# A change to a kernel

A Trainium2 kernel in raw Bass. Each change is traced through the code before it is run; then its result is given, and at the end why.

## The inputs

From the reference program:

~~~python
D_MODEL = 1024
BATCH = 1
SEQ = 256
DEPTH = 2
N_HEADS = 8
HEAD_DIM = 64
ATTN_WIDTH = N_HEADS * HEAD_DIM
CONV_WIDTH = 512
CONV_K = 31
DILATED_GROUPS = ((128, 1), (512, 4), (2048, 16))
BLK = 128
ROPE_THETA = 10000.0
N_EXPERT_GROUPS = 4
EXPERTS_PER_GROUP = 8
N_EXPERTS = N_EXPERT_GROUPS * EXPERTS_PER_GROUP
EXPERT_FF = 512
TOP_K_IN_GROUP = 2
MOE_BLOCK = 128
PLE_DIM = 256
EPS = 1e-6
NEG_INF = -1e30
W_IN_SPLITS = (ATTN_WIDTH, 2 * ATTN_WIDTH, 3 * ATTN_WIDTH,
               3 * ATTN_WIDTH + CONV_WIDTH, 3 * ATTN_WIDTH + 2 * CONV_WIDTH,
               3 * ATTN_WIDTH + 2 * CONV_WIDTH + D_MODEL)
W_IN_COLS = 3 * ATTN_WIDTH + 2 * CONV_WIDTH + 2 * D_MODEL
DEPTH_2 = 1
D_RNN = 1344
LRU_BLOCKS = 4
LRU_BLOCK_W = D_RNN // LRU_BLOCKS
CONV_W = 4
LRU_C = 8.0
N_HEADS_2 = 16
N_KV_GROUPS = 4
HEADS_PER_GROUP = N_HEADS_2 // N_KV_GROUPS
CMP_BLOCK = 32
CMP_STRIDE = 16
SEL_BLOCK = 64
N_SELECT = 16
WINDOW = 512
PHI_HIDDEN = 256
Q_BLOCK = 32
SEL_FORCED = 1e4
def setup_inputs(seed=0):
    out = dict(first_inputs(seed))
    for name, value in second_inputs(seed + 1).items():
        if name != "x":
            out[name + "_2"] = value
    return out
def setup_inputs(seed=0):
    import zlib
    import numpy as np
    out = dict(_drawn_inputs(seed))
    spreads = {}
    factors = {'b_route_group': 2.852,
     'gate_a_b_2': 8.0,
     'gate_x_b_2': 4.384,
     'phi_k_pe_2': 8.0,
     'phi_v_pe_2': 3.797,
     'q_norm_2': 8.0,
     'kc_norm_2': 8.0,
     'ks_norm_2': 8.0,
     'kw_norm_2': 8.0}
    for name, (base, spread) in spreads.items():
        noise = np.random.default_rng([zlib.crc32(name.encode()), seed]).standard_normal(out[name].shape)
        drawn = base * np.exp(spread * noise) if base else spread * noise
        out[name] = __import__('jax').numpy.asarray(drawn.astype(out[name].dtype))
    for name, factor in factors.items():
        out[name] = (out[name] * factor).astype(out[name].dtype)
    return out
~~~

## The kernel

This version passes the check below. Parts that the changes do not touch are left out, as marked.

~~~python
from contextlib import ExitStack
import concourse.bass as bass
import numpy as np
from concourse import mybir
F32 = mybir.dt.float32
U32 = mybir.dt.uint32
ALU = mybir.AluOpType
ACT = mybir.ActivationFunctionType
AX_X = mybir.AxisListType.X
P = 128
T = 256
TT = T // P
D = 1024
DC = D // P
BANK = 512
BANKS = 8
EPS = 1e-6
NEG = -1e30
DEPTH = 2
HEADS, HD = 8, 64
AW = HEADS * HD
AC = AW // P
CW = 512
CC = CW // P
TAPS = 31
# ... lines 26 to 32 stand in the diff
DILATED = ((128, 1), (512, 4), (2048, 16))
RNN, RP = 1344, 112
RC = RNN // RP
RBLOCKS = 4
# ... lines 37 to 42 left out
NCMP = (T - CMP) // STRIDE + 1
# ... lines 44 to 55 left out
C_ID, C_MASK, C_COS, C_SIN, C_HEAD, C_IOTA, C_SEEN = 0, 128, 512, 768, 1024, 1152, 1160
C_SLOT = C_SEEN + TT * NCMP
C_UPTO = C_SLOT + SLOTS
C_ONE = C_UPTO + P
C_COLS = C_ONE + P
# ... lines 61 to 94 left out
        self.eng, self.sem, self.n = eng, sem, 0
# ... lines 96 to 105 left out
def first_block_layer(nc, ctx, dram, const, keep, layer):
    R = 6
    def sb(name, shape, dt=F32):
        return ctx.enter_context(nc.sbuf_tensor("l_" + name, shape, dt))
    sems = []
    def sem(name):
        sems.append(ctx.enter_context(nc.semaphore("l_" + name)))
        return sems[-1]
    xT, hT, sq, eps, ones = keep["xT"], keep["hT"], keep["sq"], keep["eps"], keep["ones"]
    ps = keep["ps"]
    ident = const[:, C_ID:C_ID + P]
    ring = sb("ring", [P, R, 4096])
# ... lines 118 to 137 left out
    S = sb("S", [P, 2, 3 * P])
    E = sb("E", [P, 2, 3 * P])
    PT = sb("PT", [P, 2, 3 * P])
# ... lines 141 to 146 left out
    gate = sb("gate", [P, TT, EXPERTS + 2])
    place = sb("place", [P, TT, EXPERTS + 2])
    gate_over = sb("gate_over", [P, TT, EXPERTS])
    most = sb("most", [1, 1], U32)
    silu = sb("silu", [P, FC, T])
    hid = qk[:, 0]
    htok = gates_ab[:, 0].rearrange("p (t c) n -> p t (c n)", t=TT)
# ... lines 154 to 166 stand in the diff
        col[n] = at
        at += dram[n].shape[-1] // P
    n_rows = at
    TAP0 = 48
    def param(name, c):
        return par[:, col[name] + c:col[name] + c + 1]
    def tap(c, k):
# ... lines 174 to 184 stand in the diff
            if stage in ("score", "probT", "o"):
                banks[stage, i] = {"score": i % 3, "probT": 3 + i % 3, "o": 6 + i % 2}[stage]
            else:
                banks[stage, i] = n % BANKS
                n += 1
    def bank(stage, i=0):
        return ps[banks[stage, i]]
    exp_bank = ps.__getitem__
    filled = {s: sem("filled_" + s) for s in stages}
    emptied = {s: sem("emptied_" + s) for s in stages}
    landed = [sem(f"landed{i}") for i in range(R)]
    params_in = sem("params_in")
    dve_steps, act_steps = sem("dve_steps"), sem("act_steps")
    squares = {n: sem("squares_" + n) for n in ("mix", "ffn", "ple")}
    normed = {n: sem("normed_" + n) for n in ("mix", "ffn", "ple")}
    centred, conv_act, rope_raw = sem("centred"), sem("conv_act"), sem("rope_raw")
    conv_out = sem("conv_out")
# ... lines 202 to 209 stand in the diff
        return lambda: dram[name][lay, :, c0:c0 + n].rearrange("a (c p) n -> p (a c) n", p=P)
    def w_all(name):
        return lambda: dram[name][lay].rearrange("a (c p) n -> p (a c) n", p=P)
    cu0, cg0 = 3 * AW, 3 * AW + CW
    ga0, gb0 = cg0 + CW, cg0 + CW + D
    stream = [
        (w_cols("w_in", cu0), "cu", 2), (w_cols("w_in", cg0), "cg", 2),
        (w_cols("w_in", 0), "q", 2), (w_cols("w_in", AW), "k", 2), (w_cols("w_in", 2 * AW), "v", 2),
        (w_cols("w_in", ga0), "ga", 2), (w_cols("w_in", ga0 + BANK), "ga", 4),
        (w_cols("w_in", gb0), "gb", 2), (w_cols("w_in", gb0 + BANK), "gb", 4),
        (w_all("w_attn_out"), "y_a", 4), (w_all("w_conv_out"), "y_b", 4),
# ... lines 221 to 238 stand in the diff
        return slice(2 * b, 2 * b + 2)
    def flat(x):
        return x.rearrange("p c n -> p (c n)")
    def squares_and_root(act, name):
        for h in range(2):
            nc.scalar.activation(sq[:, 4 * h:4 * h + 4, :], xT[:, 4 * h:4 * h + 4, :], ACT.Square).then_inc(squares[name], 1)
# ... lines 245 to 263 left out
    def mean(pe, claim, name, src, chunks_, sem_ready, stage, step=4):
# ... lines 265 to 270 left out
    def project(claim, i, stage, n0, src, kc, cols=4):
# ... lines 272 to 277 left out
                                          src[:, k, :], start=(k == 0), stop=(k == kc - 1))
            mm.then_inc(filled[stage], 1)
    def over_block():
# ... lines 281 to 300 stand in the diff
                    for f in range(FC):
                        pe.wait_ge(emptied["gate_up"], e * 4 + (f + 1))
                        for half in range(2):
                            for k in range(DC):
                                mm = nc.tensor.matmul(ps[f][:, half * T:(half + 1) * T], slot(over_slots[half])[:, k, f * P:(f + 1) * P],
                                                      hT[:, k, :], start=(k == 0), stop=(k == DC - 1))
                        mm.then_inc(filled["gate_up"], 1)
                    pe.wait_ge(landed[2], (e + 1) * 16)
                    pe.wait_ge(emptied["gate_up"], e * 4 + 8)
                    for t in range(TT):
                        for half in range(2):
                            n = 2 * t + half
                            pe.wait_ge(emptied["down"], e * 4 + (n + 1))
# ... lines 314 to 317 left out
                            mm.then_inc(filled["down"], 1)
                pe.wait_ge(emptied["down"], EXPERTS * 4 + 4)
                for b in range(4):
                    for m in range(2):
                        for t in range(TT):
                            c = 2 * b + m
                            mm = nc.tensor.transpose(bank("turn", b)[:, m * T + t * P:m * T + (t + 1) * P],
                                                     yacc[:, t, c * P:(c + 1) * P], ident)
                    mm.then_inc(filled["turn"], 1)
            @block.gpsimd
            def _(pool):
                nc.gpsimd.memset(yacc, 0.0).then_inc(zeroed, 1)
            @block.scalar
# ... lines 331 to 337 stand in the diff
                vec = nc.vector
                dve.wait_ge(zeroed, 1)
                with dve.Fori(0, EXPERTS) as e:
                    for f in range(FC):
                        dve.wait_ge(silu_ready, e * 4 + (f + 1))
                        vec.tensor_tensor(hid[:, f, :], ps[f][:, T:2 * T], silu[:, f], ALU.mult).then_inc(emptied["gate_up"], 1)
                    dve.wait_ge(emptied["down"], e * 4 + 4)
# ... lines 345 to 351 stand in the diff
                for b in range(4):
                    dve.wait_ge(filled["turn"], b + 1)
                    x = flat(xT[:, chunks(b), :])
                    vec.tensor_tensor(x, x, bank("turn", b)[:], ALU.add)
    def ple_block():
        with nc.Block(no_gpsimd_drain=True) as block:
            @block.tensor
            def _(pe):
                claim, _ = claimer(pe)
# ... lines 361 to 380 left out
            def _(act):
                for h in range(2):
                    nc.scalar.activation(sq[:, 4 * h:4 * h + 4, :], xT[:, 4 * h:4 * h + 4, :], ACT.Square).then_inc(squares["ple"], 1)
                act.wait_ge(filled["pT"], 1)
                nc.scalar.copy(pT[:].rearrange("p c n -> p (c n)"), bank("pT")[:]).then_inc(emptied["pT"], 1)
# ... lines 386 to 392 left out
            def _(dve):
                step = Chain(dve, dve_steps)
                vec = nc.vector
                for b in range(4):
                    dve.wait_ge(filled["ple"], b + 1)
                    vec.tensor_copy(flat(gates_ab[:, 0, chunks(b), :]), bank("ple", b)[:]).then_inc(emptied["ple"], 1)
# ... lines 399 to 407 left out
    with nc.Block(no_gpsimd_drain=True) as block:
        @block.sync
        def _(sp):
            at = 0
            for n in names:
                k = dram[n].shape[-1] // P
                sp.dma_start(rows[at:at + k, :], dram[n][lay].rearrange("a (c p) -> (a c) p", p=P)).then_inc(params_in, 16)
                at += k
            sp.dma_start(taprows[:], dram["w_dw"][lay].rearrange("a k c -> (a k) c")).then_inc(params_in, 16)
            sp.dma_start(wroute[:, :, 0:GROUPS], dram["w_route_group"][lay].rearrange("a (c p) n -> p (a c) n", p=P)).then_inc(params_in, 16)
            sp.dma_start(wroute[:, :, GROUPS:], dram["w_route_expert"][lay].rearrange("a (c p) n -> p (a c) n", p=P)).then_inc(params_in, 16)
            sp.dma_start(broute[:, 0:GROUPS], dram["b_route_group"][lay]).then_inc(params_in, 16)
            sp.dma_start(broute[:, GROUPS:], dram["b_route_expert"][lay]).then_inc(params_in, 16)
            sp.dma_start(ptok[:], dram["p"][lay, 0].rearrange("a (t p) n -> p (a t) n", p=P)).then_inc(params_in, 16)
            for i, (src, _, _) in enumerate(stream):
                if i >= R:
                    _, stage, n = stream[i - R]
# ... lines 425 to 442 stand in the diff
                sp.wait_ge(landed[(N1 + j) % R], 16 * ((N1 + j) // R + 1))
        @block.tensor
        def _(pe):
            claim, last_in = claimer(pe)
            def weights(i):
                pe.wait_ge(landed[i % R], 16 * (i // R + 1))
# ... lines 449 to 478 left out
            def prob_t(h):
# ... lines 480 to 484 left out
                nc.tensor.transpose(out[:, T:3 * P], e[:, T:3 * P], ident).then_inc(filled["probT"], 1)
# ... lines 486 to 524 left out
            for b in range(4):
                out = claim("htok", b)
                t, half = b // 2, b % 2
                for c in range(4):
                    mm = nc.tensor.transpose(out[:, c * P:(c + 1) * P], hT[:, 4 * half + c, t * P:(t + 1) * P], ident)
                mm.then_inc(filled["htok"], 1)
            out = claim("place", 0)
            pe.wait_ge(mask_ready, 1)
            upto, one = const[:, C_UPTO:C_UPTO + P], const[:, C_ONE:C_ONE + P]
            nc.tensor.matmul(out[:, 0:EXPERTS], upto, gate_over[:, 0, :], start=True, stop=True)
            nc.tensor.matmul(out[:, EXPERTS:2 * EXPERTS], one, gate_over[:, 0, :], start=True, stop=False)
            nc.tensor.matmul(out[:, EXPERTS:2 * EXPERTS], upto, gate_over[:, 1, :], start=False, stop=True)
            nc.tensor.matmul(out[0:1, 2 * EXPERTS:3 * EXPERTS], one[:, 0:1], gate_over[:, 0, :], start=True, stop=False)
            nc.tensor.matmul(out[0:1, 2 * EXPERTS:3 * EXPERTS], one[:, 0:1], gate_over[:, 1, :], start=False, stop=True)\
                .then_inc(filled["place"], 1)
# ... lines 540 to 602 stand in the diff
            squares_and_root(act, "mix")
            for b in range(2):
                act.wait_ge(filled["cg"], b + 1)
                nc.scalar.activation(sig[:, b], bank("cg", b)[:], ACT.Sigmoid).then_inc(emptied["cg"], 1)
            for n, stage in enumerate(("q", "k")):
                for b in range(2):
# ... lines 609 to 615 left out
                    nc.scalar.copy(raw[:, b], src[:]).then_inc(rope_raw, 1)
            for t in range(TT):
                act.wait_ge(filled["v"], t + 1)
                nc.scalar.copy(v[:, t], bank("v", t)[:]).then_inc(emptied["v"], 1)
# ... lines 620 to 624 left out
            for h in range(HEADS + 1):
# ... lines 626 to 634 left out
                if h >= 1:
# ... lines 636 to 639 left out
                    nc.scalar.copy(PT[:, g % 2], bank("probT", g)[:, 0:3 * P]).then_inc(emptied["probT"], 1)
                    if g % 2 and g >= 3:
                        c = g // 2 - 1
                        act.wait_ge(filled["o"], 2 * c + 2)
                        nc.scalar.copy(attn[:, c, :], bank("o", c)[:, 0:T]).then_inc(emptied["o"], 1)
            act.wait_ge(filled["o"], HEADS)
            nc.scalar.copy(attn[:, AC - 1, :], bank("o", AC - 1)[:, 0:T]).then_inc(emptied["o"], 1)
# ... lines 647 to 652 left out
            act.wait_ge(emptied["w_out"], 4)
            squares_and_root(act, "ffn")
            for b in range(4):
                act.wait_ge(filled["htok"], b + 1)
                nc.scalar.copy(htok[:, b // 2, b % 2 * BANK:(b % 2 + 1) * BANK], bank("htok", b)[:]).then_inc(emptied["htok"], 1)
            act.wait_ge(lmax_ready, 1)
            for t in range(TT):
                nc.scalar.activation(rt[:, t, 4:8], logit[:, t, 0:GROUPS], ACT.Exp, bias=rt[:, t, 0:1],
# ... lines 661 to 684 stand in the diff
            vec = nc.vector
            step(vec.memset(u[:, :, 0:TAPS - 1], 0.0))
            step(vec.memset(one_row[:], 1.0))
            step(vec.memset(gate[:, :, EXPERTS:], 0.0))
            step(vec.memset(place[:, :, EXPERTS:], 0.0))
# ... lines 690 to 701 left out
            def taps(cs):
                for k in range(TAPS):
                    for c in cs:
# ... lines 705 to 709 left out
                        else:
                            vec.scalar_tensor_tensor(conv[:, c, :], x, tap(c, k), conv[:, c, :], ALU.mult, ALU.add).then_inc(conv_out, 1)
                    if k < TAPS - 1:
                        step.settle()
            def rope(n, stage):
                for b in range(2):
# ... lines 716 to 721 left out
                    vec.tensor_tensor(qk[:, n, chunks(b), :], a, r, ALU.add).then_inc(emptied[stage], 1)
# ... lines 723 to 726 left out
            for h in range(HEADS + 1):
                if h < HEADS:
# ... lines 729 to 732 left out
                    vec.scalar_tensor_tensor(s, bank("score", h)[:, 0:3 * P], HD ** -0.5, const[:, C_MASK:C_MASK + 3 * P],
                                             ALU.mult, ALU.add).then_inc(emptied["score"], 1)
# ... lines 735 to 783 left out
            dve.wait_ge(emptied["w_out"], 4)
            normalise(dve, step, "ffn")
            dve.wait_ge(filled["route"], 1)
            vec.tensor_copy(flat(logit[:]), bank("route")[:, 0:TT * ROUTES]).then_inc(emptied["route"], 1)
# ... lines 788 to 826 left out
            each(lambda t: vec.tensor_scalar(rt[:, t, 40:48], iota, rt[:, t, 28:29], rt[:, t, 30:31], ALU.is_equal, ALU.mult))
            each(lambda t: vec.tensor_scalar(rt[:, t, 48:56], iota, rt[:, t, 29:30], rt[:, t, 31:32], ALU.is_equal, ALU.mult))
            step(vec.tensor_tensor(rt[:, :, 40:48], rt[:, :, 40:48], rt[:, :, 48:56], ALU.add))
            step.settle()
            for g in range(GROUPS):
# ... lines 832 to 838 stand in the diff
            dve.wait_ge(mask_ready, 1)
            dve.wait_ge(filled["place"], 1)
            upto = bank("place")[:, 0:TT * EXPERTS].rearrange("p (t e) -> p t e", t=TT)
            step(vec.tensor_tensor(placed, upto, gate_over[:], ALU.mult))
            step(vec.tensor_reduce(top[0:1, 0, 0, 0:1], bank("place")[0:1, 2 * EXPERTS:3 * EXPERTS], AX_X, ALU.max))
            step.settle()
# ... lines 845 to 875 stand in the diff
        over_block()
    nc.end_ifs()
    clear(nc, sems)
# ... lines 879 to 881 left out
def second_block(nc, ctx, dram, const, keep, bias_rows, out):
    R = 3
    def sb(name, shape, dt=F32):
        return ctx.enter_context(nc.sbuf_tensor("b_" + name, shape, dt))
    sems = []
    def sem(name):
        sems.append(ctx.enter_context(nc.semaphore("b_" + name)))
        return sems[-1]
    xT, hT, sq, eps, ones, ps = (keep[k] for k in ("xT", "hT", "sq", "eps", "ones", "ps"))
    ident = const[:, C_ID:C_ID + P]
    ring = sb("ring", [P, R, 4096])
# ... lines 893 to 912 left out
    S, E, PT = soft[:, 0], soft[:, 1], soft[:, 2]
# ... lines 914 to 940 left out
    def hidden(c, n=1):
        reg = (region_x, region_c, region_g)[c // 12]
        return reg[:, c % 12 * T:(c % 12 + n) * T]
# ... lines 944 to 951 left out
    col, at = {}, 0
# ... lines 953 to 957 left out
    rcol, at = {}, 0
# ... lines 959 to 971 left out
    for stage, count in stages.items():
# ... lines 973 to 978 left out
    def bank(stage, i=0):
        return ps[banks[stage, i]]
    filled = {s: sem("filled_" + s) for s in stages}
    emptied = {s: sem("emptied_" + s) for s in stages}
    landed = [sem(f"landed{i}") for i in range(R)]
# ... lines 984 to 993 left out
    stream = []
# ... lines 995 to 998 left out
    for name, stage in (("gate_a_w_2", "lru_r"), ("gate_x_w_2", "lru_i")):
# ... lines 1000 to 1010 left out
    for name, stage in (("phi_k_w1_2", "hid_k"), ("phi_v_w1_2", "hid_v")):
        stream.append((dram[name][0].rearrange("(c p) n -> p c n", p=P), stage, 1))
    for name, stage in (("proj_b_2", "y_b"), ("w_out_2", "w_out")):
# ... lines 1014 to 1019 left out
    S_OF, at = {}, 0
    for i, (_, stage, _) in enumerate(stream):
        S_OF.setdefault(stage, i)
    mlp_slots = sem("mlp_slots")
    def slot(i):
        p, c, n = stream[i][0].shape
        return ring[0:p, i % R, 0:c * n].rearrange(three, c=c)
    with nc.Block(no_gpsimd_drain=True) as block:
        @block.sync
        def _(sp):
# ... lines 1030 to 1053 left out
            for i, (src, stage, n) in enumerate(stream):
# ... lines 1055 to 1057 left out
                if i >= R:
                    _, before, m = stream[i - R]
# ... lines 1060 to 1070 left out
            for b in range(4):
                sp.wait_ge(emptied["mlp_out"], b + 1)
                t, half = b // 2, b % 2
# ... lines 1074 to 1077 left out
        def _(pe):
# ... lines 1079 to 1086 left out
            def weights(i):
                pe.wait_ge(landed[i % R], 16 * (i // R + 1))
                return slot(i)
# ... lines 1090 to 1094 left out
                    mm = nc.tensor.matmul(out[:, 0:T], ones["D"][:], sq[:, c, :], start=(c == 0), stop=(c == DC - 1))
# ... lines 1096 to 1287 left out
            for s in range(8):
                w = weights(S_OF["mlp_out"] + s)
                pe.wait_ge(squared, 2 * s + 2)
                for k in range(4):
                    for b in range(4):
                        t, half = b // 2, b % 2
# ... lines 1294 to 1296 left out
            for b in range(4):
                t, half = b // 2, b % 2
# ... lines 1299 to 1303 left out
        def _(act):
# ... lines 1305 to 1346 left out
            flat = lambda x: x.rearrange("p c n -> p (c n)")
# ... lines 1348 to 1430 left out
        def _(dve):
            step = Chain(dve, dve_steps)
            vec = nc.vector
            flat = lambda x: x.rearrange("p c n -> p (c n)")
# ... lines 1435 to 1516 left out
                vec.scalar_tensor_tensor(dst, dst, param(name.removesuffix("_") + "_norm_2"), rstd[:, 0:k],
                                         ALU.mult, ALU.mult).then_inc(normed[name], 1)
# ... lines 1519 to 1575 left out
            for i in range(N + 1):
                if i < N:
# ... lines 1578 to 1581 left out
                    vec.scalar_tensor_tensor(s, bank("score", i)[:, 0:3 * P], HD ** -0.5, bias3[:, i // 2, :],
                                             ALU.mult, ALU.add).then_inc(emptied["score"], 1)
# ... lines 1584 to 1587 left out
                if i >= 1:
# ... lines 1589 to 1595 left out
                    vec.tensor_scalar(E[:, g, P:], E[:, g, P:], ssum[:, g, 1:2], None, ALU.mult).then_inc(probs_ready, 1)
            for b in range(4):
# ... lines 1598 to 1603 left out
                vec.tensor_tensor(y, y, x, ALU.add).then_inc(emptied["y_b"], 1)
            for b in range(4):
                dve.wait_ge(filled["w_out"], b + 1)
                x = flat(xT[:, 2 * b:2 * b + 2, :])
                vec.tensor_tensor(x, x, bank("w_out", b)[:], ALU.add).then_inc(emptied["w_out"], 1)
            dve.wait_ge(emptied["w_out"], 4)
            normalise("mlp", "norm_mlp_2", hT)
            for b in range(16):
                dve.wait_ge(emptied["mlp_in"], b + 1)
                x = stat[:, b % 2]
# ... lines 1614 to 1621 stand in the diff
    "proj_a", "proj_b", "w_out", "norm_mlp", "w_mlp_in", "w_mlp_out")]
def build(nc, dram, table, far, near, out):
    with ExitStack() as ctx:
        def sb(name, shape, dt=F32):
            return ctx.enter_context(nc.sbuf_tensor(name, shape, dt))
        keep = dict(xT=sb("xT", [P, DC, T]), hT=sb("hT", [P, DC, T]), sq=sb("sq", [P, DC, T]), eps=sb("eps", [P, 1]),
                    ones=dict(D=sb("ones_d", [P, P]), C=sb("ones_c", [P, P])))
        keep["ps"] = [ctx.enter_context(nc.psum_tensor(f"ps{i}", [P, BANK], F32)) for i in range(BANKS)]
        const = sb("const", [P, C_COLS])
        ps, xT = keep["ps"], keep["xT"]
        with ExitStack() as pro:
            xtok = pro.enter_context(nc.sbuf_tensor("xtok", [P, TT, D], F32))
            loaded, turned, copied = (pro.enter_context(nc.semaphore(n)) for n in ("loaded", "turned", "copied"))
            with nc.Block(no_gpsimd_drain=True) as block:
                @block.sync
                def _(sp):
                    sp.dma_start(xtok[:], dram["x"][0].rearrange("(t p) n -> p t n", p=P)).then_inc(loaded, 16)
                    sp.dma_start(const[:], table).then_inc(loaded, 16)
                @block.tensor
                def _(pe):
# ... lines 1642 to 1650 left out
                def _(dve):
# ... lines 1652 to 1654 left out
                    for b in range(4):
                        dve.wait_ge(turned, b + 1)
                        nc.vector.tensor_copy(xT[:, 2 * b:2 * b + 2, :].rearrange("p c n -> p (c n)"), ps[b][:]).then_inc(copied, 1)
            clear(nc, (loaded, turned, copied))
        with ExitStack() as one:
            with nc.Fori(0, DEPTH) as layer:
# ... lines 1661 to 1666 stand in the diff
    nc = _bacc.Bacc("TRN2", target_bir_lowering=False, num_devices=1)
# ... lines 1668 to 1673 stand in the diff
        dram[name] = nc.dram_tensor(f"in_{name}", a.shape, mybir.dt.from_np(a.dtype), kind="ExternalInput").ap()
    out = nc.dram_tensor("out_0", (1, T, D), F32, kind="ExternalOutput").ap()
    build(nc, dram, dram["table"], dram["far"], dram["near"], out)
    r = _run(nc, [arrays], core_ids=[0])
    return r.results[0]["out_0"]
~~~

## The check

Each version is built for the chip and then run in the instruction-level simulator with its race detector on. The run must end, and the outputs must be finite and agree with the reference within bounds. A version can fail by a data race, a semaphore race, a deadlock, NaN or inf, wrong values, a read of memory that it has not written, or a refusal by the build. The simulator fills memory that was never written with NaN and refuses most reads of bytes that still belong to an earlier tile.

## Change 1, to the kernel above

~~~diff
--- before.py
+++ after.py
@@ -26,7 +26,10 @@
 GROUPS, PER_GROUP, FF = 4, 8, 512
 EXPERTS = GROUPS * PER_GROUP
 FC = FF // P
-SLOTS = 64
+SLOTS = 32
+QUAD = P // SLOTS
+QUADS = EXPERTS // QUAD
+QUAD_SLABS = DC + FC
 PLE = 256
 ROUTES = GROUPS + EXPERTS
 W_IN_COLS = 3 * AW + 2 * CW + 2 * D
@@ -154,13 +157,14 @@
     yacc = htok
     spare = gates_ab[:, 1].rearrange("p c n -> p (c n)")
     y_slots = spare[:, 0:D]
-    x_slots = sq[:].rearrange("p c n -> p (c n)")[:, 0:DC * 2 * SLOTS].rearrange("p (c j s) -> p c j s", c=DC, j=2)
-    pick = spare[:, 1536:1792].rearrange("p (t j s) -> p t j s", t=TT, j=2)
-    pick_gate = spare[:, 1792:2048].rearrange("p (t j s) -> p t j s", t=TT, j=2)
-    put = S[:, 0, 0:T]
-    zrow = E[0:1].rearrange("p a n -> p (a n)")
-    hid_slots = hid.rearrange("p c n -> p (c n)")[:, 0:FC * SLOTS]
-    silu_slots = silu[:].rearrange("p c n -> p (c n)")[:, 0:FC * SLOTS]
+    flat_sq = sq[:].rearrange("p c n -> p (c n)")
+    x_slots = [flat_sq[:, DC * P * i:DC * P * (i + 1)].rearrange("p (c s) -> p c s", c=DC) for i in range(2)]
+    pick = spare[:, 1024:1280].rearrange("p (t j s) -> p t j s", t=TT, j=QUAD)
+    pick_gate = spare[:, 1280:1536].rearrange("p (t j s) -> p t j s", t=TT, j=QUAD)
+    put = [S[:].rearrange("p a n -> p (a n)")[:, T * i:T * (i + 1)] for i in range(2)]
+    silu_slots = silu[:].rearrange("p c n -> p (c n)")[:, 0:FF]
+    hid_slots = silu[:].rearrange("p c n -> p (c n)")[:, FF:2 * FF]
+    hidT = hid.rearrange("p c n -> p (c n)")[:, 0:FC * P].rearrange("p (f s) -> p f s", f=FC)
     names = ("norm_mix", "b_dw", "ln_conv_g", "ln_conv_b", "b_conv_out", "norm_ffn", "norm_ple")
     col, at = {}, 0
     for n in names:
@@ -174,11 +178,11 @@
         return par[:, TAP0 + c * TAPS + k:TAP0 + c * TAPS + k + 1]
     stages = dict(params=1, mean_mix=1, cu=2, cg=2, q=2, k=2, v=2, ga=4, gb=4, score=HEADS, probT=HEADS,
                   o=AC, y_a=4, ln_mean=1, ln_var=1, y_b=4, w_out=4, mean_ffn=1, route=1,
-                  htok=4, place=1, slots_x=2, slots_gate=2, slots_up=2, slots_down=2, slots_put=1,
+                  htok=4, place=1,
                   gate_up=FC, down=4, turn=4, pT=1, ple=4, mean_ple=1, ple_gate=4)
     banks, n = {}, 0
     for stage, count in stages.items():
-        if stage in ("gate_up", "down") or stage.startswith("slots"):
+        if stage in ("gate_up", "down"):
             n = 0
             continue
         for i in range(count):
@@ -202,8 +206,10 @@
     ln_done = sem("ln_done")
     smax_ready, exps_ready, probs_ready = sem("smax_ready"), sem("exps_ready"), sem("probs_ready")
     silu_ready = sem("silu_ready")
-    mask_ready, pick_ready, pick_gate_ready, combined = (sem(n) for n in ("mask_ready", "pick_ready", "pick_gate_ready", "combined"))
-    place_steps, zeroed = sem("place_steps"), sem("zeroed")
+    mask_ready, pick_ready, pick_gate_ready, zeroed = (sem(n) for n in ("mask_ready", "pick_ready", "pick_gate_ready", "zeroed"))
+    x_filled, x_copied, put_filled, put_copied = (sem(n) for n in ("x_filled", "x_copied", "put_filled", "put_copied"))
+    slab_used, gu_silu, hid_ready, turned_hid, hidT_ready = (sem(n) for n in ("slab_used", "gu_silu", "hid_ready", "turned_hid", "hidT_ready"))
+    y_left, y_right, part_filled, part_added = (sem(n) for n in ("y_left", "y_right", "part_filled", "part_added"))
     lmax_ready, lexp_ready, pair_ready, pexp_ready = sem("lmax"), sem("lexp"), sem("pair"), sem("pexp")
     lay = bass.ds(layer, 1)
     def w_cols(name, c0, n=BANK):
@@ -221,18 +227,14 @@
         (w_cols("w_out", 0), "w_out", 2), (w_cols("w_out", BANK), "w_out", 4),
     ]
     N0 = len(stream)
-    TURNS = EXPERTS // 2
-    PER_TURN = 6
-    N1 = N0 + PER_TURN * TURNS
+    N1 = N0 + QUAD_SLABS * QUADS
     over_slots = [N1 + 3 + j for j in range(3)]
     tail = [(w_cols("w_ple_gate", 0), "ple_gate", 2), (w_cols("w_ple_gate", BANK), "ple_gate", 4),
             (w_all("w_ple_proj"), "ple", 4)]
     def slot(i, rows_=DC, part=P):
         return ring[0:part, i % R].rearrange("p (c n) -> p c n", c=rows_)
-    def expert_weights(e, j):
-        name = ("w_exp_gate", "w_exp_up", "w_exp_down")[j % 3]
-        w = dram[name][lay, bass.ds(e * 2 + j // 3, 1)].rearrange("a b (c p) n -> p (a b c) n", p=P)
-        return w, (FC if j % 3 == 2 else DC)
+    def slab(q, j):
+        return dram["experts"][lay, q, j].rearrange("a p n -> p (a n)")
     def wide(x, n=2):
         return x.unsqueeze(1).broadcast_to([P, n, T])
     def chunks(b):
@@ -281,20 +283,21 @@
         with nc.Block(no_gpsimd_drain=True) as block:
             @block.sync
             def _(sp):
-                def load(e, j):
-                    w = dram[("w_exp_gate", "w_exp_up", "w_exp_down")[j]][lay, bass.ds(e, 1)]
-                    sp.dma_start(slot(over_slots[j], FC if j == 2 else DC), w.rearrange("a b (c p) n -> p (a b c) n", p=P))\
-                        .then_inc(landed[j], 16)
-                for j in range(3):
-                    load(0, j)
-                with sp.Fori(1, EXPERTS) as e:
-                    for j in range(3):
-                        sp.wait_ge(filled["down" if j == 2 else "gate_up"], e * 4)
-                        load(e, j)
+                def load(q, m, j):
+                    one = dram["experts"][lay, bass.ds(q, 1), :, :, m * D:(m + 1) * D].rearrange("a b j p n -> p (a b j) n")
+                    w = one[:, DC:] if j == 2 else one[:, 0:DC, j * FF:(j + 1) * FF]
+                    sp.dma_start(slot(over_slots[j], FC if j == 2 else DC), w).then_inc(landed[j], 16)
+                with sp.Fori(0, QUADS) as q:
+                    for m in range(QUAD):
+                        for j in range(3):
+                            sp.wait_ge(filled["down" if j == 2 else "gate_up"], q * (4 * QUAD) + (m * 4 + 4))
+                            load(q, m, j)
             @block.tensor
             def _(pe):
                 pe.sem_inc(emptied["gate_up"], 4)
                 pe.sem_inc(emptied["down"], 4)
+                pe.sem_inc(filled["gate_up"], 4)
+                pe.sem_inc(filled["down"], 4)
                 with pe.Fori(0, EXPERTS) as e:
                     pe.wait_ge(landed[0], (e + 1) * 16)
                     pe.wait_ge(landed[1], (e + 1) * 16)
@@ -331,7 +334,7 @@
             def _(act):
                 with act.Fori(0, EXPERTS) as e:
                     for f in range(FC):
-                        act.wait_ge(filled["gate_up"], e * 4 + (f + 1))
+                        act.wait_ge(filled["gate_up"], e * 4 + (f + 5))
                         nc.scalar.activation(silu[:, f], ps[f][:, 0:T], ACT.Silu).then_inc(silu_ready, 1)
             @block.vector
             def _(dve):
@@ -345,7 +348,7 @@
                     for t in range(TT):
                         for half in range(2):
                             n = 2 * t + half
-                            dve.wait_ge(filled["down"], e * 4 + (n + 1))
+                            dve.wait_ge(filled["down"], e * 4 + (n + 5))
                             y = yacc[:, t, half * BANK:(half + 1) * BANK]
                             vec.scalar_tensor_tensor(y, ps[4 + n][:], gate_over[:, t, bass.ds(e, 1)], y,
                                                      ALU.mult, ALU.add).then_inc(emptied["down"], 1)
@@ -425,18 +428,17 @@
                     sp.wait_ge(filled[stage], n)
                 s = src()
                 sp.dma_start(slot(i, s.shape[1]), s).then_inc(landed[i % R], 16)
-            for j in range(PER_TURN):
-                _, stage, n = stream[N0 + j - R]
-                sp.wait_ge(filled[stage], n)
-                s, k = expert_weights(0, j)
-                sp.dma_start(slot(N0 + j, k), s).then_inc(landed[(N0 + j) % R], 16)
-            with sp.Fori(1, TURNS) as e:
-                for j in range(PER_TURN):
-                    sp.wait_ge(filled["slots_" + ("gate", "up", "down")[j % 3]], (e - 1) * 2 + (j // 3 + 1))
-                    s, k = expert_weights(e, j)
-                    sp.dma_start(slot(N0 + j, k), s).then_inc(landed[(N0 + j) % R], 16)
+            for q in range(QUADS):
+                for j in range(QUAD_SLABS):
+                    i = N0 + q * QUAD_SLABS + j
+                    if i - R < N0:
+                        _, stage, n = stream[i - R]
+                        sp.wait_ge(filled[stage], n)
+                    else:
+                        sp.wait_ge(slab_used, i - R - N0 + 1)
+                    sp.dma_start(ring[:, i % R], slab(q, j)).then_inc(landed[i % R], 16)
             for j, (src, _, _) in enumerate(tail):
-                sp.wait_ge(filled["slots_" + ("gate", "up", "down")[j]], 2 * TURNS - 1)
+                sp.wait_ge(slab_used, N1 + j - R - N0 + 1)
                 s = src()
                 sp.dma_start(slot(N1 + j, s.shape[1])[:, :, 0:s.shape[2]], s).then_inc(landed[(N1 + j) % R], 16)
             for j in range(len(tail)):
@@ -540,63 +542,81 @@
             for b in range(BANKS):
                 st, n = last_in.pop(b)
                 pe.wait_ge(emptied[st], n + 1)
-            bank_x, bank_gu, banks_y, banks_out = ps[0], ps[1], ps[2:4], ps[4:8]
-            def gather(half):
-                for c in range(DC // 2):
-                    for t in range(TT):
-                        k = half * (DC // 2) + c
-                        mm = nc.tensor.matmul(bank_x[:, c * 2 * SLOTS:(c + 1) * 2 * SLOTS], htok[:, t, k * P:(k + 1) * P],
-                                              pick[:, t].rearrange("p j s -> p (j s)"), start=(t == 0), stop=(t == TT - 1))
-                mm.then_inc(filled["slots_x"], 1)
-            def gate_up(e, j):
-                for n, stage in enumerate(("slots_gate", "slots_up")):
-                    i = N0 + 3 * j + n
-                    pe.wait_ge(landed[i % R], (e + (i // R + 1)) * 16)
-                    for f in range(FC):
-                        for k in range(DC):
-                            mm = nc.tensor.matmul(bank_gu[:, (n * FC + f) * SLOTS:(n * FC + f + 1) * SLOTS], slot(i)[:, k, f * P:(f + 1) * P],
-                                                  x_slots[:, k, j], start=(k == 0), stop=(k == DC - 1))
-                    mm.then_inc(filled[stage], 1)
-            def down(e, j):
-                i = N0 + 3 * j + 2
-                pe.wait_ge(landed[i % R], (e + (i // R + 1)) * 16)
+            gate_bank, up_bank, y_banks, side_banks, part_banks = ps[0], ps[1], ps[2:4], ps[4:6], ps[6:8]
+            def gather(q):
+                pe.wait_ge(pick_ready, q + 1)
+                if q:
+                    pe.wait_ge(put_copied, q)
                 for half in range(2):
-                    for f in range(FC):
-                        mm = nc.tensor.matmul(banks_y[half][j * SLOTS:(j + 1) * SLOTS, :], hid_slots[:, f * SLOTS:(f + 1) * SLOTS],
-                                              slot(i, FC)[:, f, half * BANK:(half + 1) * BANK], start=(f == 0), stop=(f == FC - 1))
-                mm.then_inc(filled["slots_down"], 1)
-            pe.wait_ge(zeroed, 1)
-            for b in banks_out:
-                nc.tensor.matmul(b[:], zrow[:, 0:P], zrow[:, P:P + BANK], start=True, stop=False)
+                    for c in range(DC // 2):
+                        for t in range(TT):
+                            k = half * (DC // 2) + c
+                            mm = nc.tensor.matmul(side_banks[half][:, c * P:(c + 1) * P], htok[:, t, k * P:(k + 1) * P],
+                                                  pick[:, t].rearrange("p j s -> p (j s)"), start=(t == 0), stop=(t == TT - 1))
+                    mm.then_inc(x_filled, 1)
+                pe.wait_ge(pick_gate_ready, q + 1)
+                pe.wait_ge(x_copied, 2 * q + 1)
+                for t in range(TT):
+                    mm = nc.tensor.transpose(side_banks[0][:, t * P:(t + 1) * P], pick_gate[:, t].rearrange("p j s -> p (j s)"), ident)
+                mm.then_inc(put_filled, 1)
+            def combine(q):
+                pe.wait_ge(put_copied, q + 1)
+                pe.wait_ge(y_left, q + 1)
+                pe.wait_ge(y_right, q + 1)
+                for b in range(4):
+                    n = 4 * q + b
+                    if n >= 2:
+                        pe.wait_ge(part_added, n - 1)
+                    for m in range(2):
+                        c = 2 * b + m
+                        mm = nc.tensor.matmul(part_banks[b % 2][:, m * T:(m + 1) * T], y_slots[:, c * P:(c + 1) * P], put[q % 2],
+                                              start=True, stop=True)
+                    mm.then_inc(part_filled, 1)
+            def gate_up(q, c):
+                i = N0 + q * QUAD_SLABS + c
+                weights(i)
+                for out, n0 in ((gate_bank, 0), (up_bank, FF)):
+                    for j in range(QUAD):
+                        js = slice(SLOTS * j, SLOTS * (j + 1))
+                        mm = nc.tensor.matmul(out[js, :], x_slots[q % 2][:, c, js], ring[:, i % R, j * D + n0:j * D + n0 + FF],
+                                              start=(c == 0), stop=(c == DC - 1))
+                mm.then_inc(slab_used, 1)
+            def down(q, f):
+                i = N0 + q * QUAD_SLABS + DC + f
+                weights(i)
+                for half in range(2):
+                    for j in range(QUAD):
+                        js = slice(SLOTS * j, SLOTS * (j + 1))
+                        mm = nc.tensor.matmul(y_banks[half][js, :], hidT[:, f, js], ring[:, i % R, j * D + half * BANK:j * D + (half + 1) * BANK],
+                                              start=(f == 0), stop=(f == FC - 1))
+                mm.then_inc(slab_used, 1)
             pe.wait_ge(emptied["htok"], 4)
-            pe.wait_ge(pick_ready, 1)
             gather(0)
-            pe.wait_ge(emptied["slots_x"], 1)
-            gather(1)
-            with pe.Fori(0, TURNS) as e:
-                pe.wait_ge(emptied["slots_x"], e * 2 + 2)
-                gate_up(e, 0)
-                pe.wait_ge(pick_gate_ready, e + 1)
-                for t in range(TT):
-                    mm = nc.tensor.transpose(bank_x[:, t * P:(t + 1) * P], pick_gate[:, t].rearrange("p j s -> p (j s)"), ident)
-                mm.then_inc(filled["slots_put"], 1)
-                pe.wait_ge(emptied["slots_up"], e * 2 + 1)
-                down(e, 0)
-                gate_up(e, 1)
-                pe.wait_ge(emptied["slots_put"], e + 1)
-                pe.wait_ge(pick_ready, e + 2)
-                gather(0)
-                pe.wait_ge(emptied["slots_up"], e * 2 + 2)
-                down(e, 1)
-                pe.wait_ge(emptied["slots_x"], e * 2 + 3)
-                gather(1)
-                pe.wait_ge(emptied["slots_down"], e + 1)
+            for q in range(QUADS):
+                pe.wait_ge(x_copied, 2 * q + 2)
+                if q:
+                    pe.wait_ge(hid_ready, q)
                 for c in range(DC):
-                    nc.tensor.matmul(banks_out[c // 2][:, c % 2 * T:(c % 2 + 1) * T], y_slots[:, c * P:(c + 1) * P],
-                                     put, start=False, stop=False)
-            for b in banks_out:
-                mm = nc.tensor.matmul(b[:], zrow[:, 0:P], zrow[:, P:P + BANK], start=False, stop=True)
-            mm.then_inc(combined, 1)
+                    gate_up(q, c)
+                    if c == 0 and q:
+                        combine(q - 1)
+                if q < QUADS - 1:
+                    if q:
+                        pe.wait_ge(hidT_ready, q)
+                    gather(q + 1)
+                pe.wait_ge(hid_ready, q + 1)
+                if q < QUADS - 1:
+                    pe.wait_ge(x_copied, 2 * q + 4)
+                for f in range(FC):
+                    mm = nc.tensor.transpose(side_banks[1][:, f * P:(f + 1) * P], hid_slots[:, f * P:(f + 1) * P], ident)
+                mm.then_inc(turned_hid, 1)
+                pe.wait_ge(hidT_ready, q + 1)
+                if q:
+                    pe.wait_ge(y_left, q)
+                    pe.wait_ge(y_right, q)
+                for f in range(FC):
+                    down(q, f)
+            combine(QUADS - 1)
         @block.scalar
         def _(act):
             step = Chain(act, act_steps)
@@ -661,24 +681,26 @@
                                      accum_out=rt[:, t, 1:2]).then_inc(lexp_ready, 1)
             act.wait_ge(pair_ready, 1)
             nc.scalar.activation(rt[:, :, 21:22], rt[:, :, 20:21], ACT.Exp).then_inc(pexp_ready, 1)
-            def slots_x(half):
-                nc.scalar.copy(x_slots[:, half * 4:(half + 1) * 4].rearrange("p c j s -> p (c j s)"), ps[0][:])\
-                    .then_inc(emptied["slots_x"], 1)
-            def gate():
-                nc.scalar.activation(silu_slots, ps[1][:, 0:FC * SLOTS], ACT.Silu).then_inc(silu_ready, 1)
-            for half in range(2):
-                act.wait_ge(filled["slots_x"], half + 1)
-                slots_x(half)
-            with act.Fori(0, TURNS) as e:
-                act.wait_ge(filled["slots_up"], e * 2 + 1)
-                gate()
-                act.wait_ge(filled["slots_put"], e + 1)
-                nc.scalar.copy(put, ps[0][:, 0:T]).then_inc(emptied["slots_put"], 1)
-                act.wait_ge(filled["slots_up"], e * 2 + 2)
-                gate()
+            def gathered(q):
                 for half in range(2):
-                    act.wait_ge(filled["slots_x"], e * 2 + (3 + half))
-                    slots_x(half)
+                    act.wait_ge(x_filled, 2 * q + half + 1)
+                    nc.scalar.copy(x_slots[q % 2][:, half * 4:(half + 1) * 4].rearrange("p c s -> p (c s)"), ps[4 + half][:]).then_inc(x_copied, 1)
+                act.wait_ge(put_filled, q + 1)
+                if q >= 2:
+                    act.wait_ge(part_filled, 4 * (q - 1))
+                nc.scalar.copy(put[q % 2], ps[4][:, 0:T]).then_inc(put_copied, 1)
+            gathered(0)
+            for q in range(QUADS):
+                act.wait_ge(slab_used, q * QUAD_SLABS + DC)
+                nc.scalar.activation(silu_slots, ps[0][:], ACT.Silu).then_inc(gu_silu, 1)
+                if q < QUADS - 1:
+                    gathered(q + 1)
+                act.wait_ge(turned_hid, q + 1)
+                nc.scalar.copy(hidT.rearrange("p f s -> p (f s)"), ps[5][:]).then_inc(hidT_ready, 1)
+                act.wait_ge(slab_used, (q + 1) * QUAD_SLABS)
+                if q:
+                    act.wait_ge(part_filled, 4 * q)
+                nc.scalar.copy(y_slots[:, 0:BANK], ps[2][:]).then_inc(y_left, 1)
         @block.vector
         def _(dve):
             step = Chain(dve, dve_steps)
@@ -832,7 +854,6 @@
                 for t in both:
                     step(vec.tensor_scalar(gate[:, t, g * PER_GROUP:(g + 1) * PER_GROUP], rt[:, t, 40:48],
                                            rt[:, t, 24 + g:25 + g], None, ALU.mult))
-            vec.memset(zrow, 0.0).then_inc(zeroed, 1)
             step.settle()
             own, placed = gate[:, :, 0:EXPERTS], place[:, :, 0:EXPERTS]
             vec.tensor_scalar(gate_over[:], own, 0.0, None, ALU.is_gt).then_inc(mask_ready, 1)
@@ -845,31 +866,32 @@
             vec.tensor_copy(most[:], top[0:1, 0, 0, 0:1]).then_inc(emptied["place"], 1)
             step(vec.scalar_tensor_tensor(gate_over[:], placed, float(SLOTS), own, ALU.is_gt, ALU.mult))
             step.settle()
-            ids = const[:, C_SLOT:C_SLOT + SLOTS].unsqueeze(1).unsqueeze(1).broadcast_to([P, TT, 2, SLOTS])
-            def pair(x, at):
-                return x[:, :, at].unsqueeze(3).broadcast_to([P, TT, 2, SLOTS])
-            vec.tensor_tensor(pick, ids, pair(place, slice(0, 2)), ALU.is_equal).then_inc(pick_ready, 1)
-            dve.wait_ge(pick_ready, 1)
-            vec.tensor_tensor(pick_gate, pick, pair(gate, slice(0, 2)), ALU.mult).then_inc(pick_gate_ready, 1)
-            def hidden():
-                vec.tensor_tensor(hid_slots, ps[1][:, FC * SLOTS:2 * FC * SLOTS], silu_slots, ALU.mult).then_inc(emptied["slots_up"], 1)
-            with dve.Fori(0, TURNS) as e:
-                dve.wait_ge(silu_ready, e * 2 + 1)
-                hidden()
-                dve.wait_ge(filled["slots_x"], e * 2 + 2)
-                dve.wait_ge(filled["slots_put"], e + 1)
-                vec.tensor_tensor(pick, ids, pair(place, bass.ds(e * 2 + 2, 2)), ALU.is_equal).then_inc(pick_ready, 1)
-                dve.wait_ge(pick_ready, e + 2)
-                vec.tensor_tensor(pick_gate, pick, pair(gate, bass.ds(e * 2 + 2, 2)), ALU.mult).then_inc(pick_gate_ready, 1)
-                dve.wait_ge(silu_ready, e * 2 + 2)
-                hidden()
-                dve.wait_ge(filled["slots_down"], e * 2 + 2)
-                step(vec.tensor_copy(y_slots[:, 0:BANK], ps[2][:]))
-                vec.tensor_copy(y_slots[:, BANK:], ps[3][:]).then_inc(emptied["slots_down"], 1)
-            dve.wait_ge(combined, 1)
-            for b in range(4):
-                x = flat(xT[:, chunks(b), :])
-                vec.tensor_tensor(x, x, ps[4 + b][:], ALU.add)
+            ids = const[:, C_SLOT:C_SLOT + SLOTS].unsqueeze(1).unsqueeze(1).broadcast_to([P, TT, QUAD, SLOTS])
+            def quad_of(x, q):
+                return x[:, :, QUAD * q:QUAD * (q + 1)].unsqueeze(3).broadcast_to([P, TT, QUAD, SLOTS])
+            def choose(q):
+                if q:
+                    dve.wait_ge(x_filled, 2 * q)
+                    dve.wait_ge(put_filled, q)
+                vec.tensor_tensor(pick, ids, quad_of(place, q), ALU.is_equal).then_inc(pick_ready, 1)
+                dve.wait_ge(pick_ready, q + 1)
+                vec.tensor_tensor(pick_gate, pick, quad_of(gate, q), ALU.mult).then_inc(pick_gate_ready, 1)
+            def add_parts(q):
+                for b in range(4):
+                    dve.wait_ge(part_filled, 4 * q + b + 1)
+                    x = flat(xT[:, chunks(b), :])
+                    vec.tensor_tensor(x, x, ps[6 + b % 2][:], ALU.add).then_inc(part_added, 1)
+            choose(0)
+            for q in range(QUADS):
+                if q < QUADS - 1:
+                    choose(q + 1)
+                if q:
+                    add_parts(q - 1)
+                dve.wait_ge(gu_silu, q + 1)
+                vec.tensor_tensor(hid_slots, ps[1][:], silu_slots, ALU.mult).then_inc(hid_ready, 1)
+                dve.wait_ge(slab_used, (q + 1) * QUAD_SLABS)
+                vec.tensor_copy(y_slots[:, BANK:], ps[3][:]).then_inc(y_right, 1)
+            add_parts(QUADS - 1)
     clear(nc, sems)
     count = nc.values_load(most[0:1, 0:1], min_val=0, max_val=T)
     with nc.If(count > SLOTS):
@@ -1614,8 +1636,8 @@
                 vec.tensor_tensor(hidden(2 * b, 2), x, x, ALU.mult).then_inc(squared, 1)
     return sems
 _INS = ["x", "p", "norm_mix", "w_in", "w_dw", "b_dw", "ln_conv_g", "ln_conv_b", "w_attn_out", "w_conv_out", "b_conv_out",
-        "w_out", "norm_ffn", "w_route_group", "b_route_group", "w_route_expert", "b_route_expert", "w_exp_gate",
-        "w_exp_up", "w_exp_down", "norm_ple", "w_ple_proj", "w_ple_gate", "norm_final"]
+        "w_out", "norm_ffn", "w_route_group", "b_route_group", "w_route_expert", "b_route_expert",
+        "norm_ple", "w_ple_proj", "w_ple_gate", "norm_final"]
 _INS += [n + "_2" for n in (
     "norm_mix", "w_in", "conv_w", "conv_b", "gate_a_w", "gate_a_b", "gate_x_w", "gate_x_b", "lru_lambda", "phi_k_pe",
     "phi_k_w1", "phi_k_w2", "phi_v_pe", "phi_v_w1", "phi_v_w2", "q_norm", "kc_norm", "ks_norm", "kw_norm", "rel_bias",
@@ -1661,6 +1683,11 @@
                 clear(nc, first_block_layer(nc, one, dram, const, keep, layer))
         with ExitStack() as two:
             second_block(nc, two, dram, const, keep, nc.dram_tensor("bias_rows", (H2, P, SKEW), F32).ap(), out)
+def expert_slabs(w_gate, w_up, w_down):
+    gu = np.stack([np.asarray(w_gate), np.asarray(w_up)], axis=-2)
+    gu = gu.reshape(DEPTH, QUADS, QUAD, DC, P, 2 * FF).transpose(0, 1, 3, 4, 2, 5)
+    dn = np.asarray(w_down).reshape(DEPTH, QUADS, QUAD, FC, P, D).transpose(0, 1, 3, 4, 2, 5)
+    return np.concatenate([gu, dn], axis=2).reshape(DEPTH, QUADS, QUAD_SLABS, P, QUAD * D)
 def kernel(**inputs):
     import concourse.bacc as _bacc
     from concourse.bass_utils import run_bass_kernel_spmd as _run
@@ -1668,6 +1695,7 @@
     arrays, dram = {}, {}
     tables = dict(zip(("table", "far", "near"), constants()))
     tables["off"] = np.full((1, H2), NEG, np.float32)
+    tables["experts"] = expert_slabs(inputs["w_exp_gate"], inputs["w_exp_up"], inputs["w_exp_down"])
     for name, a in [(n, inputs[n]) for n in _INS] + list(tables.items()):
         a = np.ascontiguousarray(a)
         arrays[f"in_{name}"] = a
~~~

### Trace

1. Hunks in order.
 - Constants: SLOTS 64→32, QUAD=4, QUADS=8, QUAD_SLABS=12. C_UPTO and C_COLS shrink.
 - Buffers: `x_slots` pair in `sq`; `pick`, `pick_gate` in `spare`; `put` pair in `S`; `silu_slots`, `hid_slots` in `silu`; `hidT` in `hid`. `zrow` goes.
 - Stages: the five `slots_*` stages go.
 - Semaphores: thirteen are added, with `place_steps` and `combined` removed.
 - Stream: N1 and `slab(q, j)`.
 - `over_block`: loads from `experts`, `filled` offset by 4.
 - SP, PE, ACT and DVE: the expert phase is rewritten and unrolled.
 - Host: `expert_slabs`, the `_INS` list.

2. Extents. `silu` holds 4·256=1024 columns: 0:512 and 512:1024. `spare` holds 2048: `y_slots` 0:1024, `pick` 1024:1280 (2·4·32=256), `pick_gate` 1280:1536. `sq` holds 2048, so two 1024 halves. `S` holds 768 and `put` needs 512. `hid` is split by `FC` and `T`, and `hidT` takes 512. All fit without overlap. No SBUF buffer grows.

3. Host layout. `stack(axis=-2)` gives D, 2, FF, reshaped to DC, P, 1024, so expert j's gate is at j·1024 and its up at j·1024+512. The transpose gives q, c, p, j, n. The down part becomes q, f, p, j, 1024. Concatenation on axis 2 gives 12 slabs of [128, 4096], exactly a ring slot. The PE reads `j * D + n0` and `j * D + half * BANK`, which match.

4. Ring counts. The stream has 13 entries, so N1=13+96=109, as before (13+6·16). i=13..18 wait on stream[7..12]; i=19 waits `slab_used`≥1, the release of slab 13, in the same slot 1. The last slab, 108, waits for 90, which is slab 102's release. Tail j waits 91+j: 103..105 in slots 1, 2, 3, the tail's own slots. `weights(i)` waits 16·(i//6+1), at most 304. Only one DMA per slot is in flight, since a release implies that the earlier DMA landed.

5. Are four 32-row outputs in one bank legal and independent? `out[js, :]` starts at 0, 32, 64, 96 with M=32, K=128. The Trainium skill's PSUM page states that a start matmul clears bits over bank × written quadrants, so the four groups stay open over c=0..7 without touching each other. Its TensorE page allows column tile starts 0/32/64/96. All four share row tile 0, so the row-tile collision does not arise. Start 96 is new in the expert phase; the stated rule admits it.

6. First trip. `choose(0)` makes `pick_ready`=1 and `pick_gate_ready`=1. `gather(0)` fills banks 4 and 5 (`x_filled` 1, 2), then waits `x_copied`≥1 before transposing into bank 4. ACT copies both halves and `put[0]`. The PE waits `x_copied`≥2 and runs eight gate/up slabs into banks 0 and 1. `gather(1)` waits `pick_ready`≥2, and `choose(1)` needs `x_filled`≥2 and `put_filled`≥1, both present. `put_copied`≥1 frees bank 4; bank 5 is free by `x_copied`≥2. ACT then has `slab_used`≥8, does silu, and runs `gathered(1)`. DVE writes `hid_slots`. The PE waits `x_copied`≥4, transposes into bank 5, waits `hidT_ready`≥1, and runs down to `slab_used`=12. `y_left` and `y_right` become 1.

7. Middle trip, q=3. The PE waits `x_copied`≥8 and `hid_ready`≥3, so banks 0 and 1 have been read. After slab c=0, `combine(2)` waits `put_copied`≥3, `y_left`≥3, `y_right`≥3, all made in trips up to 2. Its blocks are n=8..11, waiting `part_added`≥7..10. Can DVE reach `add_parts(2)`? It first runs `choose(4)`, needing `x_filled`≥8 and `put_filled`≥4, which `gather(3)` made in trip 2. So it can. ACT's `gathered(4)` waits `part_filled`≥12, which `combine(2)` supplies. `gather(4)` waits `hidT_ready`≥3 for bank 5 and `put_copied`≥4 for bank 4; both precede it. No cycle.

8. Last trip, q=7. `combine(6)` runs, with no gather and no choose. ACT's final copy waits `part_filled`≥28, made by `combine(6)`. Final `combine(7)` waits `y_left`≥8 and `y_right`≥8; DVE's `add_parts(7)` supplies `part_added`. It ends.

9. Reuse of SBUF. `x_slots[(q+1)%2]` is rewritten after `slab_used`≥12q+8, past `gate_up(q-1)`. `put[q%2]` is rewritten after `part_filled`≥4(q-1), the end of `combine(q-2)`. Does DVE's right half of `y_slots` wait for its reader? `add_parts(q-1)` already waited `part_filled`≥4q. ACT's left half waits 4q explicitly. `hidT` is rewritten after `turned_hid`, a PE instruction behind the previous down; the skill's PSUM page says matmuls complete in program order. `silu_slots` is rewritten after slabs gated by `hid_ready`≥q.

10. `pick` and `pick_gate`: `choose(q)` waits `x_filled`≥2q and `put_filled`≥q, and DVE's own read of `pick` is covered by `pick_ready`. For `xT`, `add_parts(q)` reads what `add_parts(q-1)` wrote; block n's `part_filled` follows a PE wait on `part_added`≥n-1, which covers n-4's increment n-3.

11. Bank collisions. Banks 6 and 7 alternate: block n waits for the add of n-2. ACT reads 2 while DVE reads 3. ACT may read 5 while the PE transposes into 4. No pair shares a bank. Finished columns survive a later start in their bank, because only bits clear.

12. Does the removal of the zeroing matmul leave a gap? Each part is now start and stop with both T halves written, so nothing stale is read. `zeroed` stays for `over_block` and is cleared between.

13. `over_block`. `filled` starts at 4 by `pe.sem_inc`; the load for e=4q+m waits 4e+4, meaning trip e-1's matmuls. ACT waits e·4+f+5 and DVE e·4+n+5, offset alike. The slices give [P, 8, 512] and [P, 4, 1024], matching the slots. Slots 112..114 mod 6 are 4, 5, 0, clear of the tail weights.

14. Values. Thresholds `placed > SLOTS` and `count > SLOTS` use 32. The contents of the slot table lie in left-out lines. Other uses of `spare` 1024:1536 and `S` at this stage are also not printed; nothing shown conflicts.

15. Forecast: no fault follows from the steps. The riskiest access is the four-quadrant output at partition 96, closed by the column-tile rule; in ordering it is the rewrite of `y_slots`, closed by `act.wait_ge(part_filled, 4 * q)` and `add_parts(q - 1)`. A pass is expected, with some doubt left for a build check on start 96.

Verdict before the run: it passes the check (chance of passing: 77 in 100).

### Result

The version passed the check. It also gave the right result on a Trainium2 chip.

## Why change 1 passed

A near version failed with a data race:

~~~text
PsumBankConflict: PSUM bank conflict (core 0): PE WRITE(ps4) and the earlier Activation READ(ps4) both use PSUM bank 4, partitions 0-31, and nothing orders them: the earlier instruction is Activation instruction #81 and engine PE is only synchronized with Activation instructions through #80.
Prior Instruction I-2865 : ACT TensorCopy wait:S[l_put_filled]>=1 out=[dt.float32@l_S_set:[[768, 128], [1, 256]]] in=[dt.float32@ps4_set:[[512, 128], [1, 256]]]  update:S[l_put_copied]++1
[cut]
~~~

From that version to this one:

~~~diff
--- before.py
+++ after.py
@@ -546,4 +546,6 @@
             def gather(q):
                 pe.wait_ge(pick_ready, q + 1)
+                if q:
+                    pe.wait_ge(put_copied, q)
                 for half in range(2):
                     for c in range(DC // 2):
~~~

The easiest place to break was bank 4. `gather(q)` writes `ps[4]` twice in turn: the first half of the gathered columns, then the transposes of `pick_gate`. ACT then reads the transposes with `nc.scalar.copy(put[q % 2], ps[4][:, 0:T])`. The next gather starts in the same bank.

In this version `if q: pe.wait_ge(put_copied, q)` comes before those writes, so `gather(1)` waits for the first `put` copy. The near version lacks exactly these two lines. Its message names a PE write of `ps4` against the ACT copy that waits `l_put_filled`>=1 and raises `l_put_copied`, the copy in `gathered(0)`.

No other wait covered that pair. `x_copied`>=2 only reaches the copy before it, which fits "only synchronized with Activation instructions through #80". `pick_ready`>=2 rests on `put_filled`, which PE raises itself. `hidT_ready` is not awaited before `gather(1)` in trip 0, and the first `combine` comes in trip 1. In later trips the wait on `hidT_ready` likely orders the pair too, since ACT issues that copy after the `put` copy and its queue is FIFO.

The rule is in the message, and the Trainium skill's PSUM page agrees: two engines on one bank and quadrant must be ordered by a semaphore.

The trace in hindsight. Steps 6 and 7 decided it: "`put_copied`≥1 frees bank 4" for `gather(1)` and `put_copied`≥4 for `gather(4)`. That is the exact wait the near version lacks. Step 15 ranks other accesses as the riskiest, but the real one had been closed by then.

The counts hold on recount: slab 108 waits for 90, the tail for 91 to 93, landings reach 304, and the last `y_slots` copy waits 28. 

Step 2's extent of `hid` and step 14's slot table and earlier users of `S` and `spare` rest on left-out lines. The simulator pass settles the build doubt about output start 96, and the chip run separately shows the right result there.

To carry over. When a PSUM bank is used for two successive products in one prefetching step, check that the next step's first write waits for the reader of the last product, above all in the first trip, where waits guarded by `if q` are absent.
